# A change to a kernel

A Trainium2 kernel in raw Bass. Each change is traced through the code before it is run; then its result is given, and at the end why.

## The inputs

From the reference program:

~~~python
D_MODEL = 1024
BATCH = 1
SEQ = 256
DEPTH = 2
GRID_W = 64
CTX_LEN = 256
N_MIXERS = 3
D_FF = 2816
N_MOD = 9
EPS = 1e-6
SSD_D_INNER = 2 * D_MODEL
SSD_HEAD_DIM = 64
SSD_N_HEADS = SSD_D_INNER // SSD_HEAD_DIM
SSD_N_GROUPS = 4
SSD_D_STATE = 128
SSD_CONV_W = 5
SSD_CHUNK = 128
SSD_GN = SSD_N_GROUPS * SSD_D_STATE
SSD_CONV_DIM = SSD_D_INNER + 2 * SSD_GN
SSD_IN_DIM = SSD_D_INNER + SSD_CONV_DIM + 2 * SSD_N_HEADS
POOL_WINDOWS = (2, 4, 8, 16)
POOL_GROUPS = 4
POOL_GROUP_DIM = D_MODEL // POOL_GROUPS
HY_ORDER = 2
HY_SHORT_W = 3
HY_EMB_DIM = 33
HY_BANDS = (HY_EMB_DIM - 1) // 2
HY_FILTER_HIDDEN = 64
HY_MAX_DECAY = math.log(1e-2) / 0.3
HY_MIN_DECAY = math.log(1e-2) / 1.5
MIX_WIDTH = 2 * D_MODEL
HEAD_DIM = 128
HGRN_WIDTH = MIX_WIDTH // 2
NSA_WIDTH = MIX_WIDTH - HGRN_WIDTH
HGRN_HEADS = HGRN_WIDTH // HEAD_DIM
NSA_HEADS = NSA_WIDTH // HEAD_DIM
NSA_KV_GROUPS = 2
NSA_HEADS_PER_GROUP = NSA_HEADS // NSA_KV_GROUPS
KV_WIDTH = NSA_KV_GROUPS * HEAD_DIM
def setup_inputs(seed=0):
    out = dict(first_inputs(seed))
    for name, value in second_inputs(seed + 1).items():
        if name != "x":
            out[name + "_2"] = value
    return out
def setup_inputs(seed=0):
    import zlib
    import numpy as np
    out = dict(_drawn_inputs(seed))
    spreads = {}
    factors = {'pool_b': 3.416, 'cmp_pos_k_2': 8.0, 'cmp_b1_k_2': 64.0, 'cmp_b1_v_2': 8.0}
    for name, (base, spread) in spreads.items():
        noise = np.random.default_rng([zlib.crc32(name.encode()), seed]).standard_normal(out[name].shape)
        drawn = base * np.exp(spread * noise) if base else spread * noise
        out[name] = __import__('jax').numpy.asarray(drawn.astype(out[name].dtype))
    for name, factor in factors.items():
        out[name] = (out[name] * factor).astype(out[name].dtype)
    return out
~~~

## The kernel

This version passes the check below. Parts that the changes do not touch are left out, as marked.

~~~python
from contextlib import ExitStack
import numpy as np
import concourse.bass as bass
from concourse import mybir
F32 = mybir.dt.float32
F32R = mybir.dt.float32r
U8 = mybir.dt.uint8
ALU = mybir.AluOpType
ACT = mybir.ActivationFunctionType
AX = mybir.AxisListType
P = 128
T = 256
TT = T // P
# ... lines 14 to 19 left out
EPS = 1e-6
CH = 2048
SLOTS = 3
HEADS = 32
HP = 64
GROUPS = 4
EH = HEADS // GROUPS
INNER = HEADS * HP
# ... lines 28 to 36 left out
CMP_BLOCK, CMP_STRIDE = 32, 16
# ... lines 38 to 50 left out
G = {}
_n = 0
for _name, _count in STREAM:
    G[_name] = _n
    _n += _count
CHUNKS = _n
CHUNK_FLOATS = {G["ssd_in"]: KB * P, G["proj0"] + 22: KB * 24, G["proj1"] + 22: KB * 24}
# ... lines 58 to 64 left out
X_STAGES = ["load", "ffn0", "ffn1", "ssd_out", "ffn2", "ffn3", "pool", "ffn4", "final", "out0", "out1"]
XD = {name: 8 * (i + 1) for i, name in enumerate(X_STAGES)}
ROWS = {}
for _t, _items in enumerate([
# ... lines 69 to 72 left out
    [("ssd_norm", 16), ("pool_scale", 8), ("c", 8), ("c_ctx", 8), ("lb", 16), ("out_norm", 2), ("b1_k", 2),
     ("b1_v", 2)],
]):
    _at = 0
# ... lines 77 to 82 stand in the diff
    ident = np.eye(P, dtype=np.float32)
    s, l = np.arange(P)[:, None], np.arange(P)[None, :]
    zero = np.zeros((P, P), np.float32)
    neg = lambda ok: np.where(ok, 0.0, NEG).astype(np.float32)
# ... lines 87 to 125 left out
def two_block_kernel(nc, a, out):
    ctx = ExitStack()
    with ctx:
        base = 16512
        KIB = 1024
# ... lines 131 to 155 left out
        small = fixed("small", [P, 64])
# ... lines 157 to 160 left out
        def over(name, shape, off, dt=F32):
            assert off + int(np.prod(shape[1:])) * (1 if dt == U8 else 4) <= room, (name, off, room)
            return nc.alloc_sbuf_tensor_at(name, shape, dt, offset=region + off)
# ... lines 164 to 177 left out
        BT = over("B_T", [P, GROUPS, T], 0)
        CT = over("C_T", [P, GROUPS, T], 4 * KIB)
        Bc_tok = over("B_ctx_tok", [P, TT, GROUPS * NS], 8 * KIB)
        tokc = over("tok_cols", [P, 4, TT, 64], 12 * KIB)
        q_rows = over("q_rows", [P, T], 14 * KIB)
        dcol = over("d_skip", [P, HEADS], 15 * KIB)
        acol = over("a_cols", [P, 8], 15 * KIB + 128)
        sz = over("z_silu", [P, TT, INNER], 16 * KIB)
        dtt = [over(f"dt_tmp{i}", [P, 2 * T], 32 * KIB + 2 * KIB * i) for i in range(7)]
        hc = over("h_ctx", [P, 2, GROUPS, 512], 32 * KIB)
        xl_tok = over("x_tok", [P, TT, INNER], 48 * KIB)
        xw = [over(f"xw{i}", [P, 2, TT, 512], 64 * KIB + 8 * KIB * i) for i in range(2)]
        y = over("y", [P, TT, INNER], 64 * KIB)
        cpad = [over(f"conv_pad{i}", [P, 2, 2, T + 2 * PAD], 80 * KIB + 4224 * i) for i in range(2)]
        xsil = nc.alloc_sbuf_tensor_at("x_silu", [P, 2, 2, T], F32, offset=scratch_at)
        cacc = nc.alloc_sbuf_tensor_at("conv_acc", [P, 2, 2, T], F32, offset=scratch_at + 4 * KIB)
        qb = over("q_bcast", [P, EH, T], 32 * KIB)
        e_long = [over("e_long0", [P, EH, T], 40 * KIB),
# ... lines 196 to 201 stand in the diff
        pool_m = over("pool_m", [P, 2 * len(WINDOWS), T], 48 * KIB)
        pq = over("pool_q", [P, TT, len(WINDOWS), T], 56 * KIB)
        ps_cols = over("pool_cols", [P, 2, KB], 64 * KIB)
# ... lines 205 to 247 left out
        def col(name):
            tile, at, n = ROWS[name]
            return cols[:, tile * P + at:tile * P + at + n]
        bank = [ctx.enter_context(nc.psum_tensor(f"bank{i}", [P, 512], F32)) for i in range(8)]
        sem = {}
        def make(*names):
            for name in names:
                sem[name] = ctx.enter_context(nc.semaphore(name))
        make("consts_in", "rows_in", "x_in", "mask_in", "w2_in", "ssd_in", "pool_in", "set_up")
        landed = [ctx.enter_context(nc.semaphore(f"chunk_in{i}")) for i in range(SLOTS)]
        lo_done = [ctx.enter_context(nc.semaphore(f"lo_done{i}")) for i in range(SLOTS)]
        ada_in = [ctx.enter_context(nc.semaphore(f"ada_in{i}")) for i in range(4)]
        make("hi_done", "chunk_used",
# ... lines 261 to 264 left out
             "dve_step", "act_step")
        make("dt_taken", "dt_exp", "dt_cols", "tok_turned", "tok_done", "q_stored",
             "conv_in", "conv_done", "conv_silu", "turned", "lat_kept", "ctx_kept", "state_done", "state_kept",
             "skip_done", "off_done", "off_added", "cb_done", "cb_kept", "z_kept", "seg_done", "e_done", "m_done",
             "diag_done", "y_added", "gated", "g_root", "g_norm", "g_turned", "g_hi_kept", "g_ready")
        make("pool_first", "pool_kept", "pool_done", "pool_cols")
        make("proj_kept", "lev_diff", "lev_exp", "lev_ready", "lev_done", "lev_kept", "off_kept", "attn_zero", "lb_diff", "lb_exp",
             "hgrn_step_v", "hgrn_step_a", "scan_done", "av_done", "o_kept", "o_sq", "o_stat", "o_root", "o_recip", "o_rstd",
             "o_gated", "fin_hi_done", "fin_done", "roped", "rope_done", "win_made", "win_hi_done", "win_done", "cmp_done",
# ... lines 274 to 279 stand in the diff
        def kxn(w):
            return w.rearrange("(k p) n -> p k n", p=P)
        def chunk(c, k, n):
            return [b[c % SLOTS][:, 0:k * n].rearrange("p (k n) -> p k n", k=k) for b in (whi, wlo)]
        SSD_COLS = [INNER + 256 * c for c in (8, 9, 10, 11, 0, 1, 2, 3, 4, 5, 6, 7)]
# ... lines 285 to 294 left out
        NP_ = len(PROJ)
        TURNS = [(0, 0), (0, 1), (1, 0), (2, 0), (1, 1), (2, 1)]
# ... lines 297 to 302 left out
        block = ctx.enter_context(nc.Block())
# ... lines 304 to 321 left out
        def _(sp):
# ... lines 323 to 349 left out
            for name, (t, at, n) in ROWS.items():
                sp.dma_start(rows[at:at + n, t, :], row_src[name]).then_inc(S["rows_in"], 16)
# ... lines 352 to 390 left out
        def _(pool):
# ... lines 392 to 436 left out
            pool.dma_start(dcol[:, :], a["ssd_d"][0].partition_broadcast(P)).then_inc(S["ssd_in"], 16)
            for i in range(2):
                pool.memset(cpad[i][:, :, :, :], 0.0).then_inc(S["set_up"], 1)
# ... lines 440 to 463 stand in the diff
            pool.dma_start(pool_m[:, :, :], a["pool_tables"].rearrange("g (k p) t -> p (g k) t", p=P))\
                .then_inc(S["pool_in"], 16)
            ffn(2, [(0, 1, None), (1, FP - 1, 1)])
            ffn(3, [(0, 1, None), (1, FP - 1, None)])
            ffn(4, [(0, 1, None), (1, FP - 1, None)])
            for l in range(DEPTH):
# ... lines 470 to 472 left out
                for lev, half in enumerate(LEVELS):
# ... lines 474 to 477 left out
                    ref = hv_[:, :, 0, half - 1:half].to_broadcast([P, H2 * T // (2 * half), half])
# ... lines 479 to 481 left out
                for kv in range(2):
                    pool.memset(win[kv][:, :, :, NCMP:16], 0.0).then_inc(S["win_made"], 1)
                    for half in range(2):
                        n0 = CMP_STRIDE * half
                        pos = col("pos_v" if kv else "pos_k")[:, CMP_BLOCK * l + n0:CMP_BLOCK * l + n0 + CMP_STRIDE]
                        src = kvc[:, kv, :, :].rearrange("p g (n b) -> p b g n", b=CMP_STRIDE)[:, :, :, half:half + NCMP]
                        pool.tensor_tensor(win[kv][:, n0:n0 + CMP_STRIDE, :, 0:NCMP], src,
                                           pos.unsqueeze(2).unsqueeze(3).to_broadcast([P, CMP_STRIDE, 2, NCMP]), ALU.add)\
                            .then_inc(S["win_made"], 1)
        @block.tensor
        def _(pe):
# ... lines 493 to 504 left out
            def ada_chunk(q):
# ... lines 506 to 508 left out
                at = 4 * (q % 2)
# ... lines 510 to 515 left out
            def ada_sums(q, slot, vectors, acc=None):
# ... lines 517 to 520 left out
                for blk in range(2):
                    for v in range(vectors):
                        at = 4 * slot + 2 * blk + v
# ... lines 524 to 546 left out
            def ffn(i, beside=None):
# ... lines 548 to 586 left out
                pe.wait_ge(S["x_done"], XD[["load", "ffn0", "ssd_out", "ffn2", "pool"][i]])
# ... lines 588 to 654 left out
            def turn(i):
# ... lines 656 to 659 left out
                if xi > 0:
                    pe.wait_ge(S["lat_kept"], xi)
# ... lines 662 to 672 left out
            def states(g):
                pe.wait_ge(S["ctx_kept"], 6 + 4 * g)
                for d in range(2):
# ... lines 676 to 680 left out
                    m.then_inc(S["state_done"], 1)
            for i in range(12):
# ... lines 683 to 685 left out
                if i == 3:
                    pe.wait_ge(S["dt_cols"], 4)
                    pe.wait_ge(S["dt_exp"], 4)
                    for which, slab in enumerate((q_rows, dtt[0], dtt[5], dtt[6])):
                        for tile in range(TT):
                            at = (which * TT + tile) * 64
                            m = pe.transpose(bank[3][:, at:at + 64], slab[64:P, tile * P:(tile + 1) * P],
# ... lines 693 to 698 left out
            def z_chunk(z):
                if z >= 3:
                    pe.wait_ge(S["z_kept"], z - 2)
                elif z == 0:
                    pe.wait_ge(S["conv_in"], CONV_IN[11])
                project_tokens(c0 + 13 + z, 4 + z % 3, 256).then_inc(S["chunk_used"], 1)
            z_chunk(0)
            turn(11)
            states(3)
# ... lines 708 to 715 stand in the diff
                        pe.matmul(bank[n % 4][:, :], CT[:, g, tile * P:(tile + 1) * P], hc[:, d, g, :],
# ... lines 717 to 760 stand in the diff
                for blk in range(2):
                    f = slice(blk * P, (blk + 1) * P)
                    for k in range(KB):
                        m = mm3(bank[bk][:, blk * T:(blk + 1) * T], wh[:, k, f], wl[:, k, f], hi[:, 8 * kh + k, :],
                                lo[:, 8 * kh + k, :], kh == 0 and blk == 0 and k == 0, kh == 1 and k == KB - 1)
                m.then_inc(S["chunk_used"], 1)
            for o in range(4):
                for kh in range(2):
# ... lines 769 to 775 stand in the diff
            ffn(3)
            norm("l1_pool")
            c = G["pool"]
# ... lines 779 to 824 left out
            def score(l, br, s):
# ... lines 826 to 836 left out
                else:
                    h0 = 2 * (s - 2)
# ... lines 839 to 845 left out
            def turn_probs(l, br, n):
                nb = 2 * l + br
                part, half = TURNS[n]
# ... lines 849 to 867 left out
            def compress(l, i):
# ... lines 869 to 874 left out
                for n in range(CMP_BLOCK // 2):
                    at = (i % 2) * (CMP_BLOCK // 2) + n
# ... lines 877 to 886 left out
            for l in range(DEPTH):
                norm(f"pre{l}")
                g = G[f"proj{l}"]
                kept = NP_ * l
                for i, (_c, n, tok) in enumerate(PROJ):
                    if i >= 3:
                        pe.wait_ge(S["proj_kept"], kept + i - 2)
# ... lines 894 to 983 left out
                pe.wait_ge(S["proj_kept"], kept + NP_)
# ... lines 985 to 998 left out
                for o in range(4):
                    for kh in range(2):
                        pe.wait_ge(S["fin_done"], 8 * l + 4 * (kh + 1))
# ... lines 1002 to 1016 left out
        def _(act):
# ... lines 1018 to 1025 left out
            def squares(name, src, ready):
                for k in range(KB):
                    act.wait_ge(S["x_done"], ready(k))
                    nc.scalar.activation(scratch[:, k, :], src[:, k, :], ACT.Square).then_inc(S["squares"], 1)
# ... lines 1030 to 1074 left out
            act.dma_start(x_in[0][:, :, :], a["ctx"][0].rearrange("(i p) d -> p i d", p=P)).then_inc(S["x_in"], 16)
# ... lines 1076 to 1082 left out
            nc.scalar.activation(scv[:, :, 0], col("c"), ACT.Silu).then_inc(S["silu_c"], 1)
            nc.scalar.activation(scv[:, :, 1], col("c_ctx"), ACT.Silu).then_inc(S["silu_c"], 1)
# ... lines 1085 to 1110 left out
            nc.scalar.activation(dtt[5][R, 0:T], q_rows[R, :], ACT.Exp, bias=acol[R, 3:4]).then_inc(S["dt_exp"], 1)
            act.wait_ge(S["dt_cols"], 3)
            nc.scalar.activation(dtt[2][R, 0:T], dtt[4][R, 0:T], ACT.Exp).then_inc(S["dt_exp"], 1)
            def lat_keep(xi):
                act.wait_ge(S["turned"], 3 + 2 * xi)
                nc.scalar.activation(xl_tok[:, :, 256 * xi:256 * xi + 256],
                                     bank[3][:, :].rearrange("p (t n) -> p t n", t=TT), ACT.Copy)\
                    .then_inc(S["lat_kept"], 1)
            def state_keep(g):
                for d in range(2):
                    act.wait_ge(S["state_done"], 2 * g + d + 1)
                    nc.scalar.activation(hc[:, d, g, :], bank[d][:, :], ACT.Copy).then_inc(S["state_kept"], 1)
            for i in range(12):
# ... lines 1124 to 1127 left out
                if i >= 2:
                    act.wait_ge(S["conv_done"], i - 1)
# ... lines 1130 to 1136 left out
                act.wait_ge(S["conv_done"], i + 1)
                if i >= 5:
                    act.wait_ge(S["turned"], 2 * (i - 4) + 2)
                elif i == 1:
                    act.wait_ge(S["turned"], 1)
                elif i == 4:
                    act.wait_ge(S["turned"], 2)
                if i < 2:
                    nc.scalar.activation(BT[:, 2 * i:2 * i + 2, :], cacc[:, :, 0, :], ACT.Silu)\
                        .then_inc(S["conv_silu"], 1)
                    nc.scalar.activation(xsil[:, :, 1, :], cacc[:, :, 1, :], ACT.Silu).then_inc(S["conv_silu"], 1)
                elif i < 4:
                    nc.scalar.activation(CT[:, 2 * i - 4:2 * i - 2, :], cacc[:, :, 0, :], ACT.Silu)\
# ... lines 1150 to 1154 left out
            def z_keep(z):
                act.wait_ge(S["chunk_used"], c0 + 14 + z)
                nc.scalar.activation(sz[:, :, 256 * z:256 * z + 256],
                                     bank[4 + z % 3][:, :].rearrange("p (t n) -> p t n", t=TT), ACT.Silu)\
                    .then_inc(S["z_kept"], 1)
                hi_at(c0 + 13 + z + 3)
# ... lines 1161 to 1166 stand in the diff
                nc.scalar.activation(e_long[d][:, :, :], e_long[d][:, :, :], ACT.Exp).then_inc(S["e_done"], 1)
                nc.scalar.activation(e_short[d][:, :, :], e_short[d][:, :, :], ACT.Exp).then_inc(S["e_done"], 1)
                if d == 0:
                    act.wait_ge(S["cb_done"], g + 1)
                    if g:
# ... lines 1172 to 1197 stand in the diff
            root("lat_f1")
            rounded("lat_f1", u_hi, shifted(0, 2, 0))
            ffn(2)
            squares("l1_f0", x, after("ffn2"))
# ... lines 1202 to 1207 left out
            hi_at(G["pool"] + 2)
            for g in range(len(WINDOWS)):
                if g < len(WINDOWS) - 1:
                    act.wait_ge(S["pool_first"], g + 1)
                else:
                    act.wait_ge(S["chunk_used"], G["pool"] + 1)
# ... lines 1214 to 1224 left out
            nc.scalar.activation(small[:, 48:64], small[:, 48:64], ACT.Exp).then_inc(S["lb_exp"], 1)
            for l in range(DEPTH):
# ... lines 1227 to 1239 left out
                for i, (into, fn) in enumerate(dst):
# ... lines 1241 to 1267 left out
                    if i == AV_AT:
                        for b in range(4):
# ... lines 1270 to 1272 left out
                            nc.scalar.activation(scratch[:, 2 * b:2 * b + 2, :].rearrange("p h t -> p (h t)"),
                                                 bank[b][:, :], ACT.Square).then_inc(S["o_sq"], 1)
# ... lines 1275 to 1283 left out
                def score_exps(br, s):
# ... lines 1285 to 1290 left out
                    for hh, h in enumerate(heads):
                        at = h if s < 2 else H2 + h
                        m = nc.scalar.activation((pr0 if s < 2 else pr1)[:, h, :], bank[s % 2][:, hh * n:(hh + 1) * n],
                                                 ACT.Exp, bias=sums[:, at:at + 1], scale=SCALE,
                                                 accum_out=sums[:, 16 + at:17 + at])
                    m.then_inc(S["score_exp"], 1)
                def keep_turned(br, n):
# ... lines 1298 to 1301 left out
                    part, half = TURNS[n]
                    h0 = 4 * half
# ... lines 1304 to 1306 left out
                def hidden_silu(kv):
# ... lines 1308 to 1310 left out
                    nc.scalar.activation(hid[:, :, :].rearrange("p g n -> p (g n)"), bank[5 + kv][:, 0:32], ACT.Silu,
                                         bias=col("b1_v" if kv else "b1_k")[:, l:l + 1]).then_inc(S["cmp_silu"], 1)
# ... lines 1313 to 1331 left out
                nc.scalar.activation(prc[:, :, :, :], prc[:, :, :, :], ACT.Exp, scale=SCALE).then_inc(S["c_exp"], 1)
# ... lines 1333 to 1353 left out
                for o in range(4):
                    for kh in range(2):
                        i = 35 + 2 * o + kh
                        if kh:
# ... lines 1358 to 1360 left out
                            for blk in range(2):
                                nc.scalar.activation(scratch[:, 2 * o + blk, :], bank[o % 3][:, blk * T:(blk + 1) * T],
                                                     ACT.Square).then_inc(S["squares"], 1)
# ... lines 1364 to 1370 left out
        def _(ve):
            steps = [0]
            def step():
                steps[0] += 1
                return steps[0]
# ... lines 1376 to 1380 left out
            def lo_at(c):
                if c < CHUNKS:
                    lo(c, CHUNK_FLOATS.get(c, CH))
            def recip(name):
                n = N[name]
                ve.wait_ge(S["root_done"], n + 1)
                ve.reciprocal(rstd[n % 2][:, :], rms[n % 2][:, :]).then_inc(S["recip_done"], 1)
            def modulation(l, s, v):
                ve.wait_ge(S["mods_done"], ADA_CHUNKS * l + 4 * (3 * s + 2))
                at = 8 * (3 * s + 1)
                g0 = 8 * (3 * l + s)
                ve.scalar_tensor_tensor(mod_a[:, :], mods[l][:, at:at + 8, v], 1.0, col("norm_g")[:, g0:g0 + 8],
                                        ALU.add, ALU.mult).then_inc(S["dve_step"], 1)
# ... lines 1394 to 1427 left out
            def ffn(i, beside=None):
# ... lines 1429 to 1475 left out
                at = 8 * (6 * s + 2)
                ve.tensor_scalar(gate[:, :], mods[l][:, at:at + 8, v], 0.5, None, ALU.mult).then_inc(S["dve_step"], 1)
# ... lines 1478 to 1498 left out
            ve.tensor_copy(level_mask[:, :, :], mask_in[:, :, :]).then_inc(S["dve_step"], 1)
# ... lines 1500 to 1530 left out
            ve.tensor_scalar(v_, bank[2][R, :], acol[R, 1:2], None, ALU.add).then_inc(S["dt_taken"], 1)
# ... lines 1532 to 1534 left out
            ve.tensor_scalar(t3, e_, 2.0, None, ALU.add).then_inc(S["dve_step"], 1)
            ve.wait_ge(S["dve_step"], step())
            ve.reciprocal(t3, t3).then_inc(S["dve_step"], 1)
            ve.wait_ge(S["dve_step"], step())
            ve.tensor_tensor(z_, e_, t3, ALU.mult).then_inc(S["dve_step"], 1)
            ve.wait_ge(S["dve_step"], step())
            ve.tensor_tensor(z2, z_, z_, ALU.mult).then_inc(S["dve_step"], 1)
            ve.wait_ge(S["dve_step"], step())
            ve.tensor_scalar(pl, z2, 1.0 / 15, None, ALU.mult).then_inc(S["dve_step"], 1)
            for odd in (13, 11, 9, 7, 5, 3):
                ve.wait_ge(S["dve_step"], step())
                ve.scalar_tensor_tensor(pl, pl, 1.0 / odd, z2, ALU.add, ALU.mult).then_inc(S["dve_step"], 1)
            ve.wait_ge(S["dve_step"], step())
            ve.scalar_tensor_tensor(pl, pl, 1.0, z_, ALU.add, ALU.mult).then_inc(S["dve_step"], 1)
            ve.tensor_scalar(t1, v_, 0.0, None, ALU.max).then_inc(S["dve_step"], 1)
# ... lines 1550 to 1552 left out
            ve.scalar_tensor_tensor(dt, pl, 2.0, t1, ALU.mult, ALU.add).then_inc(S["dve_step"], 1)
            ve.wait_ge(S["dve_step"], step())
            ve.tensor_scalar(t1, dt, acol[R, 2:3], -1.0, ALU.mult, ALU.mult).then_inc(S["dve_step"], 1)
            ve.wait_ge(S["dve_step"], step())
            for s in range(2):
                ve.tensor_tensor_scan(t3[:, s * T:(s + 1) * T], ones[R, 0:1].to_broadcast([64, T]),
                                      t1[:, s * T:(s + 1) * T], 0.0, ALU.mult, ALU.add).then_inc(S["dve_step"], 1)
# ... lines 1560 to 1562 left out
            ve.tensor_copy(q_rows[RF, :], sum_f[:, 0:T]).then_inc(S["dve_step"], 1)
            ve.memset(acol[RF, 3:4], 0.0).then_inc(S["dve_step"], 1)
            ve.tensor_copy(acol[RB, 3:4], sum_b[:, T - 1:T]).then_inc(S["dve_step"], 1)
# ... lines 1566 to 1577 left out
            def ctx_keep(i):
# ... lines 1579 to 1583 left out
                else:
# ... lines 1585 to 1587 left out
                    if g >= 2:
                        ve.wait_ge(S["state_done"], 2 * (g - 1))
                    for d in range(2):
                        for tile in range(TT):
                            h0 = d * HEADS + 4 * xi
# ... lines 1593 to 1598 left out
            def conv(i):
# ... lines 1600 to 1604 left out
                for w in range(CONV_W):
                    if w:
                        ve.wait_ge(S["dve_step"], steps[0])
                    for blk in range(2):
                        acc = cacc[:, blk, 0:ns, :]
                        src = cpad[i % 2][:, blk, 0:ns, w:w + T]
                        wc = col("conv_w")[:, 24 * w + m0 + blk:24 * w + m0 + blk + 1]
                        if w == 0:
                            m = ve.tensor_scalar(acc, src, wc, col("conv_b")[:, m0 + blk:m0 + blk + 1],
                                                 ALU.mult, ALU.add)
                        else:
                            m = ve.scalar_tensor_tensor(acc, src, wc, acc, ALU.mult, ALU.add)
# ... lines 1617 to 1619 left out
                m.then_inc(S["conv_done"], 1)
            for i in range(12):
                lo_at(c0 + 4 + i)
                conv(i)
                if i in (1, 2) or i >= 5:
                    ctx_keep(i - 1)
                if i == 3:
                    ve.wait_ge(S["tok_turned"], 1)
                    ve.tensor_copy(tokc[:, :, :, :].rearrange("p w t c -> p (w t c)"), bank[3][:, :])\
# ... lines 1629 to 1638 stand in the diff
                        ve.wait_ge(S["off_done"], n + 1)
                        ve.tensor_tensor(tmp_off[:, n % 2, :].rearrange("p (h q) -> p h q", q=HP),
                                         bank[n % 4][:, :].rearrange("p (h q) -> p h q", q=HP),
                                         tokc[:, 2, tile, h0:h0 + EH].unsqueeze(2).to_broadcast([P, EH, HP]),
# ... lines 1643 to 1646 left out
                            ve.wait_ge(S["dve_step"], steps[0])
                        ve.tensor_tensor(yg, yg, tmp_off[:, (n - 1) % 2, :], ALU.add).then_inc(S["dve_step"], 1)
                        step()
            def seg(gd):
# ... lines 1651 to 1664 stand in the diff
            def decay(gd):
                g, d = gd // 2, gd % 2
                ve.wait_ge(S["e_done"], 2 * gd + 2)
                ve.wait_ge(S["cb_kept"], g + 1)
                for h in range(EH):
                    at = d * HEADS + g * EH + h
                    own = slice(P * (1 - d), P * (2 - d))
                    ve.scalar_tensor_tensor(e_long[d][:, h, :], e_long[d][:, h, :], tokc[:, 1, d, at:at + 1],
                                            cb[:, d, :], ALU.mult, ALU.mult)
                    m = ve.scalar_tensor_tensor(e_short[d][:, h, :], e_short[d][:, h, :],
                                                tokc[:, 1, 1 - d, at:at + 1], cb[:, 1 - d, own], ALU.mult, ALU.mult)
                m.then_inc(S["m_done"], 1)
            def add_diag(g):
                ve.wait_ge(S["diag_done"], 2 * g + 2)
# ... lines 1679 to 1718 stand in the diff
                        lo_at(G["ssd_out"] + 2 * o + kh + 3)
            modulation(0, 2, 0)
            recip("lat_f1")
            apply("lat_f1", x, mod_a, shifted(0, 2, 0), u_hi, u_lo)
# ... lines 1723 to 1730 left out
            lo_at(G["pool"] + 2)
            ve.tensor_tensor(ps_cols[:, 0, :], col("pool_scale"), mods[1][:, 40:48, 0], ALU.mult)\
                .then_inc(S["dve_step"], 1)
            ve.wait_ge(S["dve_step"], step())
            ve.tensor_tensor(ps_cols[:, 1, :], col("pool_b"), ps_cols[:, 0, :], ALU.mult).then_inc(S["dve_step"], 1)
            ve.wait_ge(S["dve_step"], step())
            for b in range(KB):
                ve.wait_ge(S["pool_done"], b // 2 + 1)
                ve.tensor_scalar(scratch[:, b, :], bank[b // 2][:, (b % 2) * T:(b % 2 + 1) * T], ps_cols[:, 0, b:b + 1],
                                 ps_cols[:, 1, b:b + 1], ALU.mult, ALU.add).then_inc(S["dve_step"], 1)
                ve.wait_ge(S["dve_step"], step())
                ve.tensor_tensor(x[:, b, :], x[:, b, :], scratch[:, b, :], ALU.add).then_inc(S["x_done"], 1)
# ... lines 1743 to 1751 left out
            def softmax_scale(l, total, w, gate_):
                ve.tensor_scalar(w, total, 1e-30, None, ALU.max).then_inc(S["dve_step"], 1)
                ve.wait_ge(S["dve_step"], step())
                ve.reciprocal(w, w).then_inc(S["dve_step"], 1)
                ve.wait_ge(S["dve_step"], step())
                ve.wait_ge(S["proj_kept"], NP_ * l + 23)
                ve.tensor_tensor(w, w, gate_, ALU.mult).then_inc(S["dve_step"], 1)
# ... lines 1759 to 1761 left out
            def rope(t, sin, cos, ps, shape):
                tmp = rtmp[:, 0:shape[1], 0:shape[2]]
                ve.tensor_tensor(tmp, ps, sin.unsqueeze(1).to_broadcast(shape), ALU.mult).then_inc(S["dve_step"], 1)
                ve.tensor_tensor(t, t, cos.unsqueeze(1).to_broadcast(shape), ALU.mult).then_inc(S["dve_step"], 1)
# ... lines 1766 to 1781 left out
            ve.tensor_tensor(lbc[:, 0, :], lg[:, 0, :], lg[:, 1, :], ALU.max).then_inc(S["dve_step"], 1)
# ... lines 1783 to 1786 left out
            ve.tensor_tensor(lbc[:, 0, :], e2[:, 0, :], e2[:, 1, :], ALU.add).then_inc(S["dve_step"], 1)
            ve.wait_ge(S["dve_step"], step())
            ve.reciprocal(lbc[:, 0, :], lbc[:, 0, :]).then_inc(S["dve_step"], 1)
# ... lines 1790 to 1793 left out
            ve.tensor_tensor(lbc[:, 0, :], e2[:, 0, :], e2[:, 1, :], ALU.add).then_inc(S["dve_step"], 1)
            ve.wait_ge(S["dve_step"], step())
            ve.tensor_tensor(e2[:, 1, :], lbc[:, 0, :], e2[:, 0, :], ALU.subtract).then_inc(S["dve_step"], 1)
            ve.wait_ge(S["dve_step"], step())
            ve.tensor_scalar(e2[:, 1, :], e2[:, 1, :], 0.0, None, ALU.max).then_inc(S["dve_step"], 1)
            ve.wait_ge(S["dve_step"], step())
            ve.tensor_scalar(lbc[:, 0, :], e2[:, 1, :], 2.0 ** -64, None, ALU.max).then_inc(S["dve_step"], 1)
            ve.tensor_scalar(lbc[:, 1, :], e2[:, 1, :], -1.0, 1.0, ALU.mult, ALU.add).then_inc(S["dve_step"], 1)
            step()
            ve.wait_ge(S["dve_step"], step())
            for l in range(DEPTH):
# ... lines 1805 to 1807 left out
                kept = NP_ * l
                va, aa = 3 * l, 3 * l
                lo_at(c0 + 2)
                for i in range(NP_):
                    for lev in range(NL):
                        if i == LEVEL_AT(lev) - 1:
                            bv = halves((qk, scratch)[lev % 2], LEVELS[lev])
                            ve.wait_ge(S["lev_exp"], NL * l + lev + 1)
                            ve.wait_ge(S["proj_kept"], kept + 8)
# ... lines 1817 to 1819 left out
                    if i == NP_ - 1:
                        ve.wait_ge(S["proj_kept"], kept + 27)
# ... lines 1822 to 1834 left out
                    if i == 4:
                        ve.wait_ge(S["proj_kept"], kept + 4)
# ... lines 1837 to 1873 left out
                    if i == AV_AT + 1:
                        ve.wait_ge(S["o_root"], l + 1)
                        ve.reciprocal(small[:, 32:48], small[:, 16:32]).then_inc(S["o_recip"], 1)
# ... lines 1877 to 1881 left out
                def score_max(br, s):
                    ve.wait_ge(S["score_done"], 12 * l + 6 * br + s + 1)
                    nh = 4 if s < 2 else 2
                    at = 4 * s if s < 2 else H2 + 2 * (s - 2)
# ... lines 1886 to 1890 left out
                def probs(br, part):
                    nb = 2 * l + br
                    ve.wait_ge(S["score_exp"], 6 * nb + 2 * part + 2)
                    at, n = ((0, H2), (H2, 4), (H2 + 4, 4))[part]
                    w = sums[:, 32 + at:32 + at + n]
                    h0 = (0, 0, 4)[part]
# ... lines 1897 to 1900 left out
                def keep_turned(br, n):
# ... lines 1902 to 1905 left out
                    part, half = TURNS[n]
                    h0 = 4 * half
# ... lines 1908 to 1928 left out
                ve.tensor_reduce(c_max, sc, AX.X, ALU.max).then_inc(S["dve_step"], 1)
                ve.wait_ge(S["dve_step"], step())
                ve.tensor_scalar(c_max, c_max, -1e20, None, ALU.max).then_inc(S["dve_step"], 1)
# ... lines 1932 to 1936 left out
                ve.tensor_reduce(c_sum, pc, AX.X, ALU.add).then_inc(S["dve_step"], 1)
# ... lines 1938 to 1940 left out
                ve.tensor_tensor(pc, pc, c_w.unsqueeze(2).to_broadcast([P, 16, 16]), ALU.mult).then_inc(S["c_prob"], 1)
# ... lines 1942 to 2008 left out
~~~

## The check

Each version is built for the chip and then run in the instruction-level simulator with its race detector on. The run must end, and the outputs must be finite and agree with the reference within bounds. A version can fail by a data race, a semaphore race, a deadlock, NaN or inf, wrong values, a read of memory that it has not written, or a refusal by the build. The simulator fills memory that was never written with NaN and refuses most reads of bytes that still belong to an earlier tile.

## Change 1, to the kernel above

~~~diff
--- before.py
+++ after.py
@@ -77,6 +77,8 @@
     for _name, _rows in _items:
         ROWS[_name] = (_t, _at, _rows)
         _at += _rows
+DIAG_BANKS = ((0, 1), (3, 7))
+G_BANKS = (0, 1, 2, 4)
 ROW_TILES = 5
 LAST_ROWS = 62
 def shape_constants():
@@ -196,6 +198,8 @@
                   nc.alloc_sbuf_tensor_at("e_long1", [P, EH, T], F32, offset=scratch_at)]
         e_short = [over(f"e_short{i}", [P, EH, P], 80 * KIB + 4 * KIB * i) for i in range(2)]
         cb = over("cb", [P, TT, T], 88 * KIB)
+        q_first = [over(f"q_first{i}", [P, EH // 2, T], (8, 84)[i] * KIB) for i in range(2)]
+        sq_dump = over("sq_dump", [P, TT, 512], 8 * KIB)
         tmp_off = nc.alloc_sbuf_tensor_at("y_off", [P, 2, 512], F32, offset=scratch_at)
         g_hi = over("g_hi", [P, INNER // P, T], 32 * KIB, F32R)
         g_lo = over("g_lo", [P, INNER // P, T], 16 * KIB, F32R)
@@ -274,6 +278,7 @@
              "cmp_silu", "cmp_out", "cmp_kept", "cmp_rot", "cmp_ready", "c_score", "c_diff", "c_exp", "c_prob",
              "c_turned", "c_kept", "c_av", "score_done", "score_max", "score_exp", "prob_done", "p_turned",
              "p_kept_a", "p_kept_v", "av2_done", "n_gated", "out_kept", "x_out_turned", "x_out_kept", "stored")
+        q_first_loaded = [ctx.enter_context(nc.semaphore(f"q_first_loaded{i}")) for i in range(2)]
         q_loaded = [ctx.enter_context(nc.semaphore(f"q_loaded{i}")) for i in range(2)]
         S = sem
         q_scratch = nc.dram_tensor("q_scratch", [2 * HEADS, T], F32, kind="Internal").ap()
@@ -440,24 +445,27 @@
             pool.wait_ge(S["dt_cols"], 1)
             pool.dma_start(q_scratch, q_rows[64:P, :]).then_inc(S["q_stored"], 16)
             pool.wait_ge(S["ssd_in"], 48)
-            pool.wait_ge(S["lat_kept"], 8)
-            pool.wait_ge(S["state_done"], 2 * GROUPS)
-            for t in range(TT):
-                pool.tensor_tensor(y[:, t, :].rearrange("p (h q) -> p h q", q=HP),
-                                   xl_tok[:, t, :].rearrange("p (h q) -> p h q", q=HP),
-                                   dcol[:, :].unsqueeze(2).to_broadcast([P, HEADS, HP]), ALU.mult)\
+            for t, h0, h1, kept in ((0, 0, 3 * EH, 6), (0, 3 * EH, HEADS, 8), (1, 0, 2 * EH, 8), (1, 2 * EH, HEADS, 8)):
+                pool.wait_ge(S["lat_kept"], kept)
+                pool.wait_ge(S["state_done"], 2 * (3 + t))
+                pool.tensor_tensor(y[:, t, HP * h0:HP * h1].rearrange("p (h q) -> p h q", q=HP),
+                                   xl_tok[:, t, HP * h0:HP * h1].rearrange("p (h q) -> p h q", q=HP),
+                                   dcol[:, h0:h1].unsqueeze(2).to_broadcast([P, h1 - h0, HP]), ALU.mult)\
                     .then_inc(S["skip_done"], 1)
             pool.wait_ge(S["q_stored"], 16)
             for gd in range(2 * GROUPS):
                 grp, d = gd // 2, gd % 2
                 for part in range(2):
                     if gd == 0:
+                        pool.wait_ge(*((S["state_done"], 2 * GROUPS), (S["conv_done"], 12))[part])
+                    elif gd == 1:
                         pool.wait_ge(S["off_done"], 4 * GROUPS)
                     else:
                         pool.wait_ge(S["seg_done"], 2 * (gd - 1) + part + 1)
                     h0, row = part * EH // 2, d * HEADS + grp * EH + part * EH // 2
-                    pool.dma_start(qb[:, h0:h0 + EH // 2, :], q_scratch[row:row + EH // 2, :].partition_broadcast(P))\
-                        .then_inc(q_loaded[part], 16)
+                    pool.dma_start(qb[:, h0:h0 + EH // 2, :] if gd else q_first[part][:, :, :],
+                                   q_scratch[row:row + EH // 2, :].partition_broadcast(P))\
+                        .then_inc((q_loaded if gd else q_first_loaded)[part], 16)
             pool.wait_ge(S["x_done"], XD["ssd_out"])
             for n in range(2):
                 load_ada(ADA_FIRST + 4 * FP + n, n, 1)
@@ -708,8 +716,8 @@
             pe.wait_ge(S["state_kept"], 2 * GROUPS)
             pe.wait_ge(S["lat_kept"], 8)
             n = 0
-            for g in range(GROUPS):
-                for tile in range(TT):
+            for tile in range(TT):
+                for g in range(GROUPS):
                     for d in range(2):
                         if n >= 4:
                             pe.wait_ge(S["off_added"], n - 3)
@@ -717,44 +725,48 @@
                                   start=True, stop=True).then_inc(S["off_done"], 1)
                         n += 1
             pe.wait_ge(S["off_added"], n)
+            def b_dot_c(g):
+                if g:
+                    pe.wait_ge(S["cb_kept"], g)
+                for tile in range(TT):
+                    m = pe.matmul(bank[2][:, tile * T:(tile + 1) * T], BT[:, g, tile * P:(tile + 1) * P],
+                                  CT[:, g, :], start=True, stop=True)
+                m.then_inc(S["cb_done"], 1)
+            b_dot_c(0)
             for gd in range(2 * GROUPS):
                 g, d = gd // 2, gd % 2
-                if d == 0:
-                    if g:
-                        pe.wait_ge(S["cb_kept"], g)
-                    for tile in range(TT):
-                        m = pe.matmul(bank[2][:, tile * T:(tile + 1) * T], BT[:, g, tile * P:(tile + 1) * P],
-                                      CT[:, g, :], start=True, stop=True)
-                    m.then_inc(S["cb_done"], 1)
+                if d and gd < 7:
+                    b_dot_c(g + 1)
                 if gd < 7:
                     z_chunk(gd + 1)
                 pe.wait_ge(S["m_done"], gd + 1)
-                if d == 0 and g:
-                    pe.wait_ge(S["y_added"], 2 * g)
+                if d == 0 and g >= 2:
+                    pe.wait_ge(S["y_added"], 2 * (g - 1))
                 for h in range(EH):
                     for key, m_, parts in ((d, e_long[d], (0, 1)), (1 - d, e_short[d], (1 - d,))):
                         for lt in parts:
                             lhs = m_[:, h, lt * P:(lt + 1) * P] if m_ is e_long[d] else m_[:, h, :]
-                            m = pe.matmul(bank[lt][:, h * HP:(h + 1) * HP], lhs,
+                            m = pe.matmul(bank[DIAG_BANKS[g % 2][lt]][:, h * HP:(h + 1) * HP], lhs,
                                           xl_tok[:, key, (g * EH + h) * HP:(g * EH + h + 1) * HP],
                                           start=d == 0 and h == 0 and m_ is e_long[d], stop=d == 1,
                                           skip_group_check=True)
                 m.then_inc(S["diag_done"], 1)
+            pe.wait_ge(S["z_kept"], 8)
             for u in range(INNER // P // 2):
                 g = u // 2
                 if u % 2 == 0:
                     pe.wait_ge(S["g_norm"], 2 * (g + 1))
                 if u >= 4:
                     pe.wait_ge(S["g_ready"], 2 * (u - 3))
-                if u < 2:
-                    pe.wait_ge(S["y_added"], 2 * GROUPS)
+                if u == 0:
+                    pe.wait_ge(S["y_added"], 2 * (GROUPS - 1))
                 for kk in range(2):
                     for tile in range(TT):
                         k = 2 * u + kk
-                        m = pe.transpose(bank[u % 4][:, kk * T + tile * P:kk * T + (tile + 1) * P],
+                        m = pe.transpose(bank[G_BANKS[u % 4]][:, kk * T + tile * P:kk * T + (tile + 1) * P],
                                          y[:, tile, k * P:(k + 1) * P], ident)
                 m.then_inc(S["g_turned"], 1)
-            pe.wait_ge(S["z_kept"], 8)
+            pe.wait_ge(S["y_added"], 2 * GROUPS)
             def out_chunk(c, o, kh, bk, hi, lo):
                 take(c)
                 wh, wl = chunk(c, KB, 256)
@@ -769,7 +781,7 @@
                     pe.wait_ge(S["g_ready"], 8 * (kh + 1))
                     if o == 3 and kh == 0:
                         pe.wait_ge(S["x_done"], XD["ffn1"] + 2)
-                    out_chunk(G["ssd_out"] + 2 * o + kh, o, kh, 4 + o % 3, g_hi, g_lo)
+                    out_chunk(G["ssd_out"] + 2 * o + kh, o, kh, 5 + o % 3, g_hi, g_lo)
             norm("lat_f1")
             ffn(2)
             norm("l1_f0")
@@ -1161,6 +1173,24 @@
             z_keep(0)
             lat_keep(7)
             state_keep(3)
+            def group_squares(g):
+                for tile in range(TT):
+                    un = 2 * g + tile
+                    act.wait_ge(S["gated"], un + 1)
+                    if un:
+                        act.wait_ge(S["act_step"], un)
+                    nc.scalar.activation(sq_dump[:, tile, :], y[:, tile, 512 * g:512 * g + 512], ACT.Square,
+                                         accum_out=small[:, 16 + un:17 + un]).then_inc(S["act_step"], 1)
+            def group_roots(g0, g1):
+                act.wait_ge(S["act_step"], 2 * g1)
+                nc.scalar.activation(small[:, 24 + 2 * g0:24 + 2 * g1], small[:, 16 + 2 * g0:16 + 2 * g1], ACT.Sqrt,
+                                     bias=EPS, scale=1.0 / 512).then_inc(S["g_root"], 1)
+            def g_rounded(u):
+                act.wait_ge(S["g_turned"], u + 1)
+                for kk in range(2):
+                    k = 2 * u + kk
+                    nc.scalar.activation(g_hi[:, k, :], bank[G_BANKS[u % 4]][:, kk * T:(kk + 1) * T], ACT.Identity,
+                                         scale=col("ssd_norm")[:, k:k + 1], bias=0.0).then_inc(S["g_hi_kept"], 1)
             for gd in range(2 * GROUPS):
                 g, d = gd // 2, gd % 2
                 act.wait_ge(S["seg_done"], 2 * gd + 2)
@@ -1172,26 +1202,18 @@
                         act.wait_ge(S["m_done"], 2 * g)
                     nc.scalar.activation(cb[:, :, :].rearrange("p k t -> p (k t)"), bank[2][:, :], ACT.Copy)\
                         .then_inc(S["cb_kept"], 1)
-                if gd < 7:
-                    z_keep(gd + 1)
-            act.wait_ge(S["diag_done"], 2 * GROUPS)
-            for g in range(GROUPS):
-                for tile in range(TT):
-                    act.wait_ge(S["gated"], 2 * g + tile + 1)
-                    un = 2 * g + tile
-                    at = 16 + un
-                    nc.scalar.activation(e_long[un // 4][:, 2 * (un % 4):2 * (un % 4) + 2, :].rearrange("p h t -> p (h t)"),
-                                         y[:, tile, 512 * g:512 * g + 512], ACT.Square,
-                                         accum_out=small[:, at:at + 1]).then_inc(S["act_step"], 1)
-            act.wait_ge(S["act_step"], 8)
-            nc.scalar.activation(small[:, 24:32], small[:, 16:24], ACT.Sqrt, bias=EPS, scale=1.0 / 512)\
-                .then_inc(S["g_root"], 1)
-            for u in range(INNER // P // 2):
-                act.wait_ge(S["g_turned"], u + 1)
-                for kk in range(2):
-                    k = 2 * u + kk
-                    nc.scalar.activation(g_hi[:, k, :], bank[u % 4][:, kk * T:(kk + 1) * T], ACT.Identity,
-                                         scale=col("ssd_norm")[:, k:k + 1], bias=0.0).then_inc(S["g_hi_kept"], 1)
+                if gd:
+                    z_keep(gd)
+                if d == 0 and g >= 2:
+                    group_squares(g - 2)
+            group_squares(GROUPS - 2)
+            group_roots(0, GROUPS - 1)
+            for u in range(2):
+                g_rounded(u)
+            group_squares(GROUPS - 1)
+            group_roots(GROUPS - 1, GROUPS)
+            for u in range(2, INNER // P // 2):
+                g_rounded(u)
             for o in range(7):
                 hi_at(G["ssd_out"] + o + 3)
             squares("lat_f1", x, after("ssd_out"))
@@ -1629,10 +1651,10 @@
                         .then_inc(S["tok_done"], 1)
             lo_at(c0 + 16)
             ctx_keep(11)
-            ve.wait_ge(S["skip_done"], TT)
             n = 0
-            for g in range(GROUPS):
-                for tile in range(TT):
+            for tile in range(TT):
+                for g in range(GROUPS):
+                    ve.wait_ge(S["skip_done"], (1 + (g == 3), 3 + g // 2)[tile])
                     for d in range(2):
                         h0 = d * HEADS + g * EH
                         yg = y[:, tile, 512 * g:512 * g + 512]
@@ -1651,14 +1673,18 @@
                 g, d = gd // 2, gd % 2
                 if gd >= 2:
                     ve.wait_ge(S["diag_done"], gd - 1)
+                if gd == 1:
+                    ve.wait_ge(S["seg_done"], 2)
                 for h in range(EH):
                     if h % (EH // 2) == 0:
-                        ve.wait_ge(q_loaded[h // (EH // 2)], 16 * (gd + 1))
+                        part = h // (EH // 2)
+                        ve.wait_ge(q_loaded[part] if gd else q_first_loaded[part], 16 * max(gd, 1))
                     at = d * HEADS + g * EH + h
-                    ve.scalar_tensor_tensor(e_long[d][:, h, :], qb[:, h, :], tokc[:, 0, d, at:at + 1],
+                    q_of = qb[:, h, :] if gd else q_first[h // (EH // 2)][:, h % (EH // 2), :]
+                    ve.scalar_tensor_tensor(e_long[d][:, h, :], q_of, tokc[:, 0, d, at:at + 1],
                                             mask_b if d else mask_f, ALU.subtract, ALU.min)
                     own = slice(P * (1 - d), P * (2 - d))
-                    m = ve.scalar_tensor_tensor(e_short[d][:, h, :], qb[:, h, own], tokc[:, 0, 1 - d, at:at + 1],
+                    m = ve.scalar_tensor_tensor(e_short[d][:, h, :], q_of[:, own], tokc[:, 0, 1 - d, at:at + 1],
                                                 mask_b[:, P:T] if d else mask_f[:, 0:P], ALU.subtract, ALU.min)
                     if h % (EH // 2) == EH // 2 - 1:
                         m.then_inc(S["seg_done"], 1)
@@ -1679,40 +1705,47 @@
                 ve.wait_ge(S["z_kept"], 2 * g + 2)
                 for tile in range(TT):
                     yg = y[:, tile, 512 * g:512 * g + 512]
-                    ve.tensor_tensor(yg, yg, bank[tile][:, :], ALU.add).then_inc(S["y_added"], 1)
+                    ve.tensor_tensor(yg, yg, bank[DIAG_BANKS[g % 2][tile]][:, :], ALU.add).then_inc(S["y_added"], 1)
                     ve.wait_ge(S["y_added"], 2 * g + tile + 1)
                     ve.tensor_tensor(yg, yg, sz[:, tile, 512 * g:512 * g + 512], ALU.mult).then_inc(S["gated"], 1)
             ve.wait_ge(S["dve_step"], steps[0])
-            seg(0)
             for gd in range(2 * GROUPS):
-                if gd < 7:
-                    seg(gd + 1)
+                seg(gd)
+                if gd >= 2:
+                    lo_at(c0 + 15 + gd)
+                if gd % 2 and gd > 1:
+                    add_diag(gd // 2 - 1)
                 decay(gd)
-                if gd % 2 == 0 and gd:
-                    add_diag(gd // 2 - 1)
-                if gd < 7:
-                    lo_at(c0 + 17 + gd)
-            add_diag(GROUPS - 1)
-            ve.wait_ge(S["g_root"], 1)
-            ve.reciprocal(small[:, 16:24], small[:, 24:32]).then_inc(S["dve_step"], 1)
-            ve.wait_ge(S["dve_step"], step())
-            for g in range(GROUPS):
-                for tile in range(TT):
-                    yg = y[:, tile, 512 * g:512 * g + 512]
-                    at = 16 + 2 * g + tile
-                    ve.tensor_scalar(yg, yg, small[:, at:at + 1], None, ALU.mult).then_inc(S["g_norm"], 1)
-            for k in range(INNER // P):
+            lo_at(c0 + 23)
+            def group_norm(g0, g1):
+                ve.wait_ge(S["g_root"], 1 if g0 == 0 else 2)
+                ve.reciprocal(small[:, 16 + 2 * g0:16 + 2 * g1], small[:, 24 + 2 * g0:24 + 2 * g1])\
+                    .then_inc(S["dve_step"], 1)
+                ve.wait_ge(S["dve_step"], step())
+                for g in range(g0, g1):
+                    for tile in range(TT):
+                        yg = y[:, tile, 512 * g:512 * g + 512]
+                        at = 16 + 2 * g + tile
+                        ve.tensor_scalar(yg, yg, small[:, at:at + 1], None, ALU.mult).then_inc(S["g_norm"], 1)
+            def g_rest(k):
                 ve.wait_ge(S["g_hi_kept"], k // 2 * 2 + 2)
-                ve.scalar_tensor_tensor(g_lo[:, k, :], bank[k // 2 % 4][:, (k % 2) * T:(k % 2 + 1) * T],
+                ve.scalar_tensor_tensor(g_lo[:, k, :], bank[G_BANKS[k // 2 % 4]][:, (k % 2) * T:(k % 2 + 1) * T],
                                         col("ssd_norm")[:, k:k + 1], g_hi[:, k, :].bitcast(F32),
                                         ALU.mult, ALU.subtract).then_inc(S["g_ready"], 1)
+            group_norm(0, GROUPS - 1)
+            add_diag(GROUPS - 1)
+            for k in range(4):
+                g_rest(k)
+            group_norm(GROUPS - 1, GROUPS)
+            for k in range(4, INNER // P):
+                g_rest(k)
             for o in range(4):
                 for kh in range(2):
                     if kh:
                         ve.wait_ge(S["chunk_used"], G["ssd_out"] + 2 * o + 2)
                         for blk in range(2):
                             b = 2 * o + blk
-                            ve.scalar_tensor_tensor(x[:, b, :], bank[4 + o % 3][:, blk * T:(blk + 1) * T],
+                            ve.scalar_tensor_tensor(x[:, b, :], bank[5 + o % 3][:, blk * T:(blk + 1) * T],
                                                     mods[0][:, 8 * 5 + b, 0:1], x[:, b, :], ALU.mult, ALU.add)\
                                 .then_inc(S["x_done"], 1)
                     if 2 * o + kh < 7:
~~~

### Trace

1. Hunks in order.
   - `DIAG_BANKS`, `G_BANKS`: new bank tables.
   - `q_first` (two 4 KiB tiles at 8 and 84 KiB), `sq_dump` (4 KiB at 8 KiB).
   - Two semaphores, `q_first_loaded`.
   - Pool: `skip_done` goes from 2 to 4 pieces; gd 0 loads go to `q_first`; gd 1 waits on `off_done`.
   - PE: off loop becomes tile-outer; `b_dot_c` one group ahead; diag banks alternate; transposes use banks 0,1,2,4; out chunks use 5,6,7.
   - ACT: squares, roots and rounding split by group; `z_keep(gd)` one trip later.
   - VE: off loop reordered, `seg` reads `q_first`, main loop reordered, tail split 3+1 groups.

2. Skip pieces. `y` tile 0 is 64-72 KiB, over `xw[0]`; tile 1 is 72-80, over `xw[1]`. `state_done` ≥ 2*(3+t) is 6 for t=0 and 8 for t=1. The two-deep guard `if g >= 2: ve.wait_ge(S["state_done"], 2 * (g - 1))` fits `xw[g % 2]`: groups 0 and 2 are read by value 6, group 3 by 8. The first piece reads heads 0-23, columns 0-1535, which `lat_kept` 6 covers (6*256 = 1536). The others wait for 8.

3. VE waits for these: tile 0 groups 0-2 take 1, group 3 takes 2; tile 1 groups 0,1 take 3, groups 2,3 take 4. Pieces end at heads 24, 32, 16, 32, so each `yg` is written before its add. PE and VE both run tile, group, d, so n names the same product on each side; the last is n=15, and `off_done` reaches 16.

4. Does `q_first[0]` land on live `Bc_tok` (8-12 KiB)? Part 0 waits for `state_done` 8, the last state matmul. `q_first[1]` at 84-88 lies over `cpad[0]`'s tail, `cpad[1]` and `e_short[1]`. Part 1 waits for `conv_done` 12, after the last conv read. The first new writer of `e_short[1]` is `seg(1)`, and `if gd == 1: ve.wait_ge(S["seg_done"], 2)` puts it after every read in `seg(0)`. Both tiles fit under `cb`, which already ends at 90 KiB.

5. Load counts. gd 0 waits 16 on `q_first_loaded[part]`. gd 1 is the first on `q_loaded[part]` and waits 16; gd 7 waits 112 after seven loads. Only one is in flight per part: the gd 2 load waits for `seg_done` 3+part, itself after the gd 1 load. gd 1 writes `qb` (32-40), part of `hc`; `off_done` 16 ends the reads of `hc`. `seg(0)` writes `e_long[0]` (40-48, also `hc`) after VE has consumed all 16 products.

6. Diagonal banks. g=0: banks 0,1 after `off_added` 16. g=1: banks 3,7; bank 3 was freed by the same wait. Bank 7's earlier users are in lines left out; no printed line shows one live here. g=2 waits for `y_added` 2, so `add_diag(0)` has read 0,1. g=3 waits for 4, so `add_diag(1)` has read 3,7. Each bank's `start` is on h=0 of d=0 with the long operand, parts 0 and 1, so both banks get one.

7. Does the main loop deadlock? VE trip 3: `seg(3)` needs `diag_done` 2; `add_diag(0)` needs `diag_done` 2 and `z_kept` 2, and `z_keep(1)` is in ACT trip 1. PE trip 4 needs `y_added` 2, already given. Trip 5: `diag_done` 4 follows `m_done` 4 from `decay(3)`. Trip 7: `diag_done` 6 follows `decay(5)`, `z_kept` 6 comes in ACT trip 5. ACT trip 4's `group_squares(0)` needs `gated` 2, from VE trip 3; trip 6 needs 4, from trip 5. None waits on a later VE trip.

8. `b_dot_c` runs at gd 1, 3, 5 for groups 1, 2, 3, each after `cb_kept` g. ACT's copy into single `cb` waits for `m_done` 2g, so `decay(2g-1)` has read it. For g=1, PE gives `cb_done` 2 at trip 1 before waiting for `m_done` 2.

9. Weight pipeline. VE issues `lo_at` c0+17..c0+22 in trips 2..7, then c0+23: the same seven as before. Chunk c0+15+gd needs its hi part, from `z_keep(gd-1)` in ACT trip gd-1. That needs `z_chunk(gd-1)`, issued in PE trip gd-2. PE trip 3 uses chunk c0+17, and VE makes it in trip 2. `z_chunk(z)` waits for `z_kept` z-2, so z=7 needs 5, reached in ACT trip 4, before that trip's squares. `z_keep(7)` in trip 7 makes hi of c0+23. The chain moves.

10. Squares. `sq_dump` shares 8-12 KiB with `q_first[0]`; its first write is in ACT trip 4, after `seg_done` 10, so `seg(0)` has read it. `if un: act.wait_ge(S["act_step"], un)` orders reuse of each half. The old target `e_long` and its `diag_done` wait go together. Roots wait for `act_step` 6 and then 8; they read `small` 16-21 and 22-23. The first reciprocal overwrites 16-21 after `g_root` 1, disjoint from later sums in 22-23.

11. Tail cycle? VE: `group_norm(0,3)`, `add_diag(3)`, `g_rest(0..3)`, `group_norm(3,4)`, the rest. ACT: rounding 0,1, squares 3, root, rounding 2..7. PE transposes u=0..5 need `g_norm` 2, 4, 6 only, plus `g_ready` 2 and 4 for u=4,5, which come from `g_rest(0..3)`. ACT then needs `gated` 8, given by `add_diag(3)` before `g_rest`. u=6 needs `g_norm` 8 and `g_ready` 6, both reachable.

12. Tail banks and overlays. Banks 0,1 need group 2 read: `y_added` 6. Bank 2 was emptied by the fourth `cb` copy, before `m_done` 7, which PE has met. Bank 4 is covered by `z_kept` 8, now ahead of the transposes. Banks 3,7 are still being read by `add_diag(3)`; PE writes 7 only after `y_added` 8. `g_hi` k=0..3 covers 32-36, `qb`, past `seg_done` 16; the later part over `e_long[0]` follows `g_turned`, hence the diag reads. `g_lo` k=0..3 covers 16-20, while group 3 of `sz` sits at 22-24 and 30-32; k≥4 follows `g_root` 2, hence `gated` 8.

13. Out chunks: o=3 reuses bank 5 and waits for `XD["ffn1"] + 2`, the two reads of o=0; the VE reader uses the same `5 + o % 3`. Whether `norm("lat_f1")` writes bank 7 while o=2 is being evacuated depends on lines left out.

14. Operands: Pool touches SBUF only, `q_of[:, own]` is a plain slice, and one PSUM input feeds each VE add. Nothing illegal appears.

15. Weighing: no printed line gives a fault. The riskiest new access is `q_first[1]` under `e_short[1]`, closed by the `seg_done` 2 wait; bank 7 is the remaining unseen exposure. The forecast is that it passes.

Verdict before the run: it passes the check (chance of passing: 82 in 100).

### Result

The version passed the check.

## Why change 1 passed

A near version failed with a semaphore race:

~~~text
SemaphoreRace: DVE (I-15450) waits for semaphore $232 q_loaded0 >= 16, which can be met by Pool (I-811) (incremented it to 16) and also by Pool (I-815) (incremented it to 32): on hardware the wait may pass after either.
~~~

From that version to this one:

~~~diff
--- before.py
+++ after.py
@@ -279,4 +279,5 @@
              "c_turned", "c_kept", "c_av", "score_done", "score_max", "score_exp", "prob_done", "p_turned",
              "p_kept_a", "p_kept_v", "av2_done", "n_gated", "out_kept", "x_out_turned", "x_out_kept", "stored")
+        q_first_loaded = [ctx.enter_context(nc.semaphore(f"q_first_loaded{i}")) for i in range(2)]
         q_loaded = [ctx.enter_context(nc.semaphore(f"q_loaded{i}")) for i in range(2)]
         S = sem
@@ -464,5 +465,6 @@
                     h0, row = part * EH // 2, d * HEADS + grp * EH + part * EH // 2
                     pool.dma_start(qb[:, h0:h0 + EH // 2, :] if gd else q_first[part][:, :, :],
-                                   q_scratch[row:row + EH // 2, :].partition_broadcast(P)).then_inc(q_loaded[part], 16)
+                                   q_scratch[row:row + EH // 2, :].partition_broadcast(P))\
+                        .then_inc((q_loaded if gd else q_first_loaded)[part], 16)
             pool.wait_ge(S["x_done"], XD["ssd_out"])
             for n in range(2):
@@ -1676,5 +1678,6 @@
                 for h in range(EH):
                     if h % (EH // 2) == 0:
-                        ve.wait_ge(q_loaded[h // (EH // 2)], 16 * (gd + 1))
+                        part = h // (EH // 2)
+                        ve.wait_ge(q_loaded[part] if gd else q_first_loaded[part], 16 * max(gd, 1))
                     at = d * HEADS + g * EH + h
                     q_of = qb[:, h, :] if gd else q_first[h // (EH // 2)][:, h % (EH // 2), :]
~~~

The easiest place to break is the pair of loads for gd 0 and gd 1. Before the change, the gd 1 load waited for `seg_done` 1+part, which Vector signals only after its gd 0 wait, so that increment could not precede the wait. Now gd 1 waits for `off_done` 16 alone, so its load can be in flight beside the gd 0 load.

The near version put both on `q_loaded[part]`. The message shows `q_loaded0 >= 16` met by Pool I-811 (to 16) or I-815 (to 32), likely part 0 of gd 0 and of gd 1.

The passing line is `.then_inc((q_loaded if gd else q_first_loaded)[part], 16)`, with `16 * max(gd, 1)` on the wait. `q_first_loaded` takes one load per part. On `q_loaded`, the gd 2 load waits for `seg_done` 3+part, given after Vector's wait for 16, and so on to 112.

The deciding rule, that a wait must not be satisfiable by different unordered increments, is the message's. The Trainium skill's DMA page gives the chip's reason: engines finish independently, so two DMAs in flight on one semaphore can fill the count before the first has landed. A chip run of the near version: not run.

The trace in hindsight. Step 5 decided it: it put gd 0 on `q_first_loaded` and gd 1 as the first load on `q_loaded`.

Step 5 is false in "Only one is in flight per part". The gd 0 and gd 1 loads of one part can overlap, since gd 1 waits only for `off_done` 16; one is in flight per semaphore. Step 15 names `q_first[1]` under `e_short[1]`, a sound check, but the near version broke on the semaphore.

Step 2 took the `xw` slot from left-out lines; steps 6 and 13 left bank 7's other users open. The pass settles these doubts for the simulator. No second fault was named.

To carry over. When a DMA's issue wait is weakened so that two loads can overlap, check that no semaphore wait can be met by either load's increments. If neither the consumer's signal nor a wait for the first load's completion separates them, and a wait is for the first load alone, the loads need separate semaphores.
